# Reordering the attention-output sum-of-squares on ScalarE within the pair loop, with the matching semaphore bookkeeping on VectorE

A Trainium2 kernel in raw Bass, reviewed for correctness before it was run.

## The reference

~~~python
import math
import jax, jax.numpy as jnp
from jax import lax
import numpy as np
D_MODEL = 1024
BATCH = 1
SEQ = 512
DEPTH = 1
POOL_WINDOWS = (2, 4, 8, 16)
POOL_WIDTH = D_MODEL // 2
POOL_GROUP = POOL_WIDTH // len(POOL_WINDOWS)
ATTN_WIDTH = D_MODEL - POOL_WIDTH
HEAD_DIM = 64
N_HEADS = ATTN_WIDTH // HEAD_DIM
IN_WIDTH = POOL_WIDTH + 3 * ATTN_WIDTH
MOBA_BLOCK = 256
MOBA_TOP_K = 3
QUERY_CHUNK = 32
NUM_BUCKETS = 32
MAX_DISTANCE = 128
D_FF = 4 * D_MODEL
EPS = 1e-6
kernel_name = "hymba_pool_moba_sandwich_block"
def rmsnorm(x, g):
    xf = x.astype(jnp.float32)
    y = xf * lax.rsqrt(jnp.mean(xf * xf, axis=-1, keepdims=True) + EPS)
    return (y * g.astype(jnp.float32)).astype(x.dtype)
def t5_bucket(dist):
    n = jnp.maximum(dist, 0)
    max_exact = NUM_BUCKETS // 2
    n_safe = jnp.maximum(n, max_exact).astype(jnp.float32)
    large = max_exact + (jnp.log(n_safe / max_exact) / math.log(MAX_DISTANCE / max_exact)
                         * (NUM_BUCKETS - max_exact)).astype(jnp.int32)
    large = jnp.minimum(large, NUM_BUCKETS - 1)
    return jnp.where(n < max_exact, n, large)
def pool_mixer(u, w_pool, pool_scale):
    b, s, _ = u.shape
    uf = u.astype(jnp.float32).reshape(b, s, len(POOL_WINDOWS), POOL_GROUP)
    csum = jnp.cumsum(uf, axis=1)
    pos = jnp.arange(1, s + 1, dtype=jnp.float32)
    pooled = []
    for gi, w in enumerate(POOL_WINDOWS):
        c = csum[:, :, gi]
        prev = jnp.pad(c, ((0, 0), (w, 0), (0, 0)))[:, :s]
        cnt = jnp.minimum(pos, float(w))[None, :, None]
        pooled.append((c - prev) / cnt)
    mixed = (jnp.stack(pooled, axis=2) - uf).astype(u.dtype)
    y = jnp.einsum('bsgc,gcd->bsgd', mixed, w_pool).reshape(b, s, POOL_WIDTH)
    return y * pool_scale
def moba_attention(q, k, v, rel_bias):
    b, s, h, dh = q.shape
    n_blocks = -(-s // MOBA_BLOCK)
    s_pad = n_blocks * MOBA_BLOCK
    pad = ((0, 0), (0, s_pad - s), (0, 0), (0, 0))
    q, k, v = [jnp.pad(t, pad).transpose(0, 2, 1, 3) for t in (q, k, v)]
    scale = HEAD_DIM ** -0.5
    k_blocks = k.reshape(b, h, n_blocks, MOBA_BLOCK, dh)
    v_blocks = v.reshape(b, h, n_blocks, MOBA_BLOCK, dh)
    k_mean = jnp.mean(k_blocks.astype(jnp.float32), axis=3)
    gate = jnp.einsum('bhsd,bhnd->bhsn', q.astype(jnp.float32), k_mean)
    q_block = jnp.arange(s_pad) // MOBA_BLOCK
    past = jnp.arange(n_blocks)[None, :] < q_block[:, None]
    gate = jnp.where(past, gate, -jnp.inf)
    top_k = min(MOBA_TOP_K, n_blocks)
    _, sel = lax.top_k(gate, top_k)
    sel_valid = sel < q_block[:, None]
    n_chunks = s_pad // QUERY_CHUNK
    def to_chunks(t):
        t = t.reshape((b, h, n_chunks, QUERY_CHUNK) + t.shape[3:])
        return jnp.moveaxis(t, 2, 0)
    bias_table = rel_bias.T.astype(jnp.float32)
    bi = jnp.arange(b)[:, None, None, None]
    hi = jnp.arange(h)[None, :, None, None]
    offs = jnp.arange(MOBA_BLOCK)
    def chunk_attn(args):
        q_c, sel_c, valid_c, ci = args
        q_pos = ci * QUERY_CHUNK + jnp.arange(QUERY_CHUNK)
        k_sel = k_blocks[bi, hi, sel_c]
        v_sel = v_blocks[bi, hi, sel_c]
        s_sel = jnp.einsum('bhcd,bhcknd->bhckn', q_c, k_sel).astype(jnp.float32) * scale
        k_pos_sel = sel_c[..., None] * MOBA_BLOCK + offs
        s_sel = s_sel + bias_table[hi[..., None], t5_bucket(q_pos[:, None, None] - k_pos_sel)]
        s_sel = jnp.where(valid_c[..., None], s_sel, -jnp.inf)
        s_sel = s_sel.reshape(b, h, QUERY_CHUNK, top_k * MOBA_BLOCK)
        own = (ci * QUERY_CHUNK) // MOBA_BLOCK
        k_own = lax.dynamic_index_in_dim(k_blocks, own, axis=2, keepdims=False)
        v_own = lax.dynamic_index_in_dim(v_blocks, own, axis=2, keepdims=False)
        dist_own = q_pos[:, None] - (own * MOBA_BLOCK + offs)[None, :]
        s_own = (jnp.einsum('bhcd,bhnd->bhcn', q_c, k_own).astype(jnp.float32) * scale
                 + bias_table[:, t5_bucket(dist_own)][None])
        s_own = jnp.where(dist_own >= 0, s_own, -jnp.inf)
        p = jax.nn.softmax(jnp.concatenate([s_sel, s_own], axis=-1), axis=-1).astype(v.dtype)
        p_sel = p[..., :top_k * MOBA_BLOCK].reshape(b, h, QUERY_CHUNK, top_k, MOBA_BLOCK)
        p_own = p[..., top_k * MOBA_BLOCK:]
        return (jnp.einsum('bhckn,bhcknd->bhcd', p_sel, v_sel)
                + jnp.einsum('bhcn,bhnd->bhcd', p_own, v_own))
    out = lax.map(chunk_attn, (to_chunks(q), to_chunks(sel), to_chunks(sel_valid),
                               jnp.arange(n_chunks, dtype=jnp.int32)))
    out = jnp.moveaxis(out, 0, 2).reshape(b, h, s_pad, dh)[:, :, :s]
    return out.transpose(0, 2, 1, 3).reshape(b, s, h * dh)
def setup_inputs(seed: int = 0) -> dict:
    key = jax.random.key(seed)
    ks = jax.random.split(key, 16)
    L = DEPTH
    nrm = lambda k, shape, sc: jax.random.normal(k, shape, jnp.float32) * sc
    gain = lambda k, shape: 1.0 + 0.05 * jax.random.normal(k, shape, jnp.float32)
    return {
        "x": jax.random.normal(ks[0], (BATCH, SEQ, D_MODEL), jnp.float32),
        "g_mix_pre": gain(ks[1], (L, D_MODEL)),
        "w_in": nrm(ks[2], (L, D_MODEL, IN_WIDTH), D_MODEL ** -0.5),
        "w_pool": nrm(ks[3], (L, len(POOL_WINDOWS), POOL_GROUP, POOL_GROUP), POOL_GROUP ** -0.5),
        "pool_scale": 1.0 + 0.1 * jax.random.normal(ks[4], (L, POOL_WIDTH), jnp.float32),
        "rel_bias": nrm(ks[5], (NUM_BUCKETS, N_HEADS), 0.5),
        "g_pool_out": gain(ks[6], (L, POOL_WIDTH)),
        "g_attn_out": gain(ks[7], (L, ATTN_WIDTH)),
        "w_out": nrm(ks[8], (L, D_MODEL, D_MODEL), D_MODEL ** -0.5),
        "g_mix_post": gain(ks[9], (L, D_MODEL)),
        "g_mlp_pre": gain(ks[10], (L, D_MODEL)),
        "w_up": nrm(ks[11], (L, D_MODEL, D_FF), D_MODEL ** -0.5),
        "w_down": nrm(ks[12], (L, D_FF, D_MODEL), D_FF ** -0.5),
        "g_mlp_post": gain(ks[13], (L, D_MODEL)),
    }
def reference(x, g_mix_pre, w_in, w_pool, pool_scale, rel_bias, g_pool_out, g_attn_out,
              w_out, g_mix_post, g_mlp_pre, w_up, w_down, g_mlp_post):
    b, s, _ = x.shape
    for i in range(DEPTH):
        h = rmsnorm(x, g_mix_pre[i])
        z = h @ w_in[i]
        u, q, k, v = jnp.split(z, [POOL_WIDTH, POOL_WIDTH + ATTN_WIDTH,
                                   POOL_WIDTH + 2 * ATTN_WIDTH], axis=-1)
        y_pool = rmsnorm(pool_mixer(u, w_pool[i], pool_scale[i]), g_pool_out[i])
        y_attn = moba_attention(q.reshape(b, s, N_HEADS, HEAD_DIM),
                                k.reshape(b, s, N_HEADS, HEAD_DIM),
                                v.reshape(b, s, N_HEADS, HEAD_DIM), rel_bias)
        y_attn = rmsnorm(y_attn, g_attn_out[i])
        mix = jnp.concatenate([y_pool, y_attn], axis=-1) @ w_out[i]
        x = x + rmsnorm(mix, g_mix_post[i])
        h = rmsnorm(x, g_mlp_pre[i])
        ff = jnp.square(jax.nn.relu(h @ w_up[i])) @ w_down[i]
        x = x + rmsnorm(ff, g_mlp_post[i])
    return x
_drawn_inputs = setup_inputs
def setup_inputs(seed=0):
    import zlib
    import numpy as np
    out = dict(_drawn_inputs(seed))
    spreads = {}
    factors = {}
    for name, (base, spread) in spreads.items():
        noise = np.random.default_rng([zlib.crc32(name.encode()), seed]).standard_normal(out[name].shape)
        drawn = base * np.exp(spread * noise) if base else spread * noise
        out[name] = __import__('jax').numpy.asarray(drawn.astype(out[name].dtype))
    for name, factor in factors.items():
        out[name] = (out[name] * factor).astype(out[name].dtype)
    return out
~~~

## The kernel before

This version passed the check below.

Parts that the change does not touch are left out, as marked.

~~~python
from contextlib import ExitStack
import concourse.bass as bass
from concourse import mybir
F32 = mybir.dt.float32
F16 = mybir.dt.float16
ALU = mybir.AluOpType
ACT = mybir.ActivationFunctionType
AX = mybir.AxisListType.X
ds = bass.ds
P = 128
SEQ, D = 512, 1024
NT = SEQ // P
KC = D // P
HALF = 512
POOL_W = D // 2
WINDOWS = (2, 4, 8, 16)
NG = len(WINDOWS)
PAD = max(WINDOWS)
HD = 64
NPAIR = POOL_W // P
STEPS = 2 * NT
D_FF = 4 * D
NF = D_FF // P
BUCKETS = 32
NEAR = 2 * P
SPAN = 3 * P
WS = 32.0
EPS = 1e-6
MASKED = -1e30
UNIT = 1024
RAW = 4
SLOT_V = 0
SLOT_Q, SLOT_K, SLOT_U = 4, 5, 6
U_ORDER = (3, 0, 1, 2)
SLOT_YA, SLOT_YP = 0, 4
SLOT_SQ = 2
SLOT_MIX = (7, 8, 10, 11)
D_WO, D_UP = 8, 12
ND = NF // 2
def loads_until(d):
    return sum(32 if 2 <= e < D_WO else 16 for e in range(d % RAW, d + 1, RAW))
def hybrid_layer(nc, x, w_in, w_pool, pool_scale, rel_bias, g_mix_pre, g_pool_out, g_attn_out,
                 w_out, g_mix_post, g_mlp_pre, w_up, w_down, g_mlp_post, bucket_rows, edge_table, out):
    ctx = ExitStack()
    with ctx:
        def sb(name, shape, dt=F32):
            return ctx.enter_context(nc.sbuf_tensor(name, shape, dt))
        def sem(name):
            return ctx.enter_context(nc.semaphore(name))
# ... lines 50 to 87 left out
        u_pad, win_a, win_b = (scr[:, 3072 + 528 * n:3600 + 528 * n] for n in range(3))
        y_tok = scr[:, 4656:5168].rearrange("p (t n) -> p t n", t=NT)
        junk1 = scr[:, 5168:5680]
        xs2 = [scr[:, 0:1024], scr[:, 1024:2048]]
        row_mix_post, row_mlp_pre, junk2, row_mlp_post = (scr[:, 2048 + 1024 * n:3072 + 1024 * n] for n in range(4))
# ... lines 93 to 96 left out
        neg_max, row_sum, row_inv = stat[:, 8:12], stat[:, 12:16], stat[:, 16:20]
        ss_attn = stat[:, 20:36]
        r_branches, r_pool, r_attn = stat[:, 36:44], stat[:, 36:40], stat[:, 40:44]
        ss_mix, r_mix, ss_x1, r_x1 = stat[:, 44:48], stat[:, 48:52], stat[:, 52:56], stat[:, 56:60]
# ... lines 101 to 104 left out
        bank = [ctx.enter_context(nc.psum_tensor(f"bank{i}", [P, HALF], F32)) for i in range(8)]
        S, PT, O, J = bank[0:2], bank[2:4], bank[4:6], bank[6:8]
        q_psum = J[1][:]
        q_reversed = bass.AP(q_psum.tensor, q_psum.offset + P - 1, [list(q_psum.ap[0]), [P, NT], [-1, P]])
        rows_dram = nc.dram_tensor("diag_rows_dram", (8, SPAN), F32, kind="Internal").ap()
# ... lines 110 to 126 left out
        table_loaded, pad_ready = sem("table_loaded"), sem("pad_ready")
        score_mm, biased, max_ready, exp_done, pT_mm, pT_hi, pT_lo, inv_ready, pv_mm, y_normed = (
            sem(n) for n in ("score_mm", "biased", "max_ready", "exp_done", "pT_mm", "pT_hi", "pT_lo",
                             "inv_ready", "pv_mm", "y_normed"))
        y_squared, yT_mm, yT_hi, yT_lo = (sem(n) for n in ("y_squared", "yT_mm", "yT_hi", "yT_lo"))
        pm_mm, pm_sq, pm_hi, pm_lo, branch_ss_mm, branch_ss, attn_ss = (
            sem(n) for n in ("pm_mm", "pm_sq", "pm_hi", "pm_lo", "branch_ss_mm", "branch_ss", "attn_ss"))
# ... lines 134 to 150 left out
        def _(sp):
# ... lines 152 to 165 left out
            columns = []
            for n in range(NPAIR):
                columns += [POOL_W + n * P, 2 * POOL_W + n * P, U_ORDER[n] * P]
            for d in range(2, D_WO):
# ... lines 170 to 193 left out
            with sp.Fori(0, ND // RAW) as i:
                for s in range(RAW):
                    sp.wait_ge(split_lo, i * RAW + (D_UP + s - RAW + 1))
                    sp.dma_start(raw[:, s, :].rearrange("p (c n) -> p c n", n=2 * P),
                                 w_up_chunks[:, :, ds(i * (RAW * 2 * P) + s * 2 * P, 2 * P)]).then_inc(raw_in[s], 16)
            with sp.Fori(0, ND // RAW) as i:
                for s in range(RAW):
                    sp.wait_ge(split_lo, i * RAW + (D_UP + ND + s - RAW + 1))
                    sp.dma_start(raw[:, s, :].rearrange("p (c n) -> p c n", n=D),
                                 w_down_chunks[:, ds(i * (2 * RAW) + 2 * s, 2), :]).then_inc(raw_in[s], 16)
            for t in range(NT):
                for h in range(2):
# ... lines 206 to 211 left out
        def _(pool):
# ... lines 213 to 227 left out
            link(nc.gpsimd.memset(nhalf[:], -0.5))
            pool.sem_inc(pool_const, 1)
            def rsqrt(dst, src, n, scale, eps):
                v = shifted[:, used[0]:used[0] + n]
# ... lines 232 to 299 left out
            act.wait_ge(raw_in[d % RAW], i * 16 + loads_until(d))
            nc.scalar.activation(split_dst(d, 0), raw_halves(d), ACT.Copy, scale=WS).then_inc(split_hi, 1)
        def split_lo_op(dve, d, i=0):
            dve.wait_ge(split_hi, i * RAW + (d + 1))
            nc.vector.scalar_tensor_tensor(out=split_dst(d, 1), in0=raw_halves(d), scalar=WS, in1=split_dst(d, 0),
                                           op0=ALU.mult, op1=ALU.subtract).then_inc(split_lo, 1)
        def wo_raw(p):
            return raw_flat[:, ds(p * (2 * UNIT), 2 * UNIT)].rearrange("p (s n) -> p s n", s=2)
        def wo_dst(p, part):
            return wo_flat[:, ds(p * (4 * UNIT), 4 * UNIT)].rearrange("p (s a n) -> p s a n", s=2, a=2)[:, :, part, :]
        @block.scalar
        def _(act):
            act.dma_start(pre_rows, g_mix_pre.rearrange("a (c n) -> (a c) n", n=P)).then_inc(pre_in, 16)
            act.wait_ge(pool_const, 1)
            nc.scalar.activation(junk0[:, 0:1], ones[:], ACT.Square).then_inc(table_loaded, 1)
            act.wait_ge(table_loaded, 1)
            for t in range(NT):
                act.wait_ge(x_in[t], 16)
                if t >= 1:
                    act.wait_ge(x_squared, t)
                nc.scalar.activation(junk0, x_tok[:, t, :], ACT.Square,
                                     accum_out=ss_x[:, t:t + 1]).then_inc(x_squared, 1)
            def first_split_hi(unit, cols):
                return nc.scalar.activation(big[:, unit, 0, cols], raw_halves(0)[:, unit, cols], ACT.Copy, scale=WS)
            def input_hi(chunks):
                for c in chunks:
                    act.wait_ge(xT_mm, c + 1)
                    nc.scalar.activation(hT[:, 0, c, :], bank[c][:], ACT.Copy, scale=pre_gain(c)).then_inc(hT_hi, 1)
            act.wait_ge(raw_in[0], 16)
            first_split_hi(0, slice(0, HALF)).then_inc(first_hi, 1)
            input_hi(range(0, 4))
            first_split_hi(0, slice(HALF, UNIT)).then_inc(first_hi, 1)
            first_split_hi(1, slice(0, UNIT)).then_inc(split_hi, 1)
            input_hi(range(4, KC))
            for d in range(1, D_WO):
                split_hi_op(act, d)
            act.wait_ge(const_in, 16 * 10)
            nc.scalar.activation(wp[:, 0:NG * P], wp_raw, ACT.Copy,
                                 scale=WS).then_inc(wp_hi, 1)
            for t in range(NT):
                act.wait_ge(v_mm, t + 1)
                nc.scalar.activation(v_hi[:, t, :], bank[t][:], ACT.Copy, scale=1 / WS).then_inc(v_hi_done, 1)
            def qk_parts(p):
                act.wait_ge(qk_proj, 2 * p + 2)
                nc.scalar.activation(kT[:, 0, :], J[0][:], ACT.Copy, scale=1 / WS).then_inc(qk_hi, 1)
                nc.scalar.activation(by_tile(qT[:, 0, :]), q_reversed, ACT.Copy, scale=1 / WS / 8).then_inc(qk_hi, 1)
            def exp_step(p, s):
                n = (s % NT + 1) * P
                act.wait_ge(max_ready, p * STEPS + (s + 1))
                if s >= 2:
                    act.wait_ge(pT_mm, p * STEPS + (s - 1))
                c = s % 4
                nc.scalar.activation(prob[s % 2][:, 0:n], S[s % 2][:, 0:n], ACT.Exp, bias=neg_max[:, c:c + 1],
                                     accum_out=row_sum[:, c:c + 1]).then_inc(exp_done, 1)
            def pool_branch_hi(p, src):
                act.wait_ge(pm_mm, p + 1)
                nc.scalar.activation(sq_pool[:, ds(p * SEQ, SEQ)], src[:], ACT.Square,
                                     scale=vecs[:, ds(p + 3 * NG, 1)]).then_inc(pm_sq, 1)
                nc.scalar.activation(flat[:, ds(p * UNIT + SLOT_YP * 2 * UNIT, SEQ)], src[:], ACT.Copy,
                                     scale=vecs[:, ds(p + 4 * NG, 1)]).then_inc(pm_hi, 1)
            def pair(p, last):
                exp_step(p, 0)
                act.wait_ge(u_mm, p + 1)
                nc.scalar.activation(u_pad[:, PAD:], O[0][:], ACT.Copy, scale=1 / WS).then_inc(u_copied, 1)
                for s in range(STEPS):
                    n = (s % NT + 1) * P
                    act.wait_ge(pT_mm, p * STEPS + (s + 1))
                    if s >= 2:
                        act.wait_ge(pv_mm, p * STEPS + (s - 1))
                    nc.scalar.activation(pT[s % 2][:, 0, 0:n], PT[s % 2][:, 0:n], ACT.Copy).then_inc(pT_hi, 1)
                    if s + 1 < STEPS:
                        exp_step(p, s + 1)
                    if s == 5:
                        act.wait_ge(pooled, p + 1)
                        nc.scalar.activation(flat[:, ds((p * 3 + SLOT_U) * (2 * UNIT), SEQ)], win_a[:, PAD:],
                                             ACT.Copy).then_inc(mixed_hi, 1)
                if last:
                    pool_branch_hi(p, S[0])
                else:
                    nc.scalar.activation(wo_dst(p, 0), wo_raw(p), ACT.Copy, scale=WS).then_inc(split_hi, 1)
                    act.wait_ge(score_mm, p * STEPS + STEPS)
                    qk_parts(p + 1)
                act.wait_ge(y_normed, p * STEPS + STEPS)
                for t in range(NT):
                    ins = nc.scalar.activation(junk1[:, t * P:(t + 1) * P], y_tok[:, t, :], ACT.Square,
                                               accum_out=ss_attn[:, ds(p * NT + t, 1)])
                ins.then_inc(y_squared, 1)
                act.wait_ge(yT_mm, p + 1)
                y_chunk = flat[:, ds(p * UNIT, SEQ)]
                nc.scalar.activation(y_chunk, PT[0][:], ACT.Copy,
                                     scale=vecs[:, ds(p + 2 * NG, 1)]).then_inc(yT_hi, 1)
                if not last:
                    pool_branch_hi(p, O[1])
                act.wait_ge(y_squared, p + 1)
            qk_parts(0)
            for d in range(D_WO, D_WO + NPAIR - 1):
                act.wait_ge(raw_in[d % RAW], loads_until(d))
            with act.Fori(0, NPAIR - 1) as p:
                pair(p, False)
            pair(NPAIR - 1, True)
            act.wait_ge(mixed_ready, NG)
            for row, gain in ((row_mix_post, g_mix_post), (row_mlp_pre, g_mlp_pre), (row_mlp_post, g_mlp_post)):
                act.dma_start(row, bass.AP(gain.tensor, gain.offset, [[0, P], [1, D]])).then_inc(late_rows_in, 16)
            for d in range(D_UP - 1, D_UP + 2):
                if d == D_UP - 1:
                    act.wait_ge(wp_lo, 1)
                    act.wait_ge(vec_ready, 3)
                    act.wait_ge(rows_out, 16)
                split_hi_op(act, d)
            def pool_share(t):
                for h in range(2):
                    act.wait_ge(outp_mm, 2 * t + h + 1)
                    nc.scalar.activation(mix(t)[:, h * HALF:(h + 1) * HALF], out_bank("pool", t, h)[:], ACT.Copy,
                                         scale=r_pool[:, t:t + 1]).then_inc(outp_scaled, 1)
            def mix_square(t):
                act.wait_ge(mix_ready, 2 * (t + 1))
                if t >= 1:
                    act.wait_ge(x1_squared, t)
                nc.scalar.activation(junk2, mix(t), ACT.Square, accum_out=ss_mix[:, t:t + 1]).then_inc(mix_squared, 1)
            def x1_square(t):
                act.wait_ge(x1_ready, t + 1)
                act.wait_ge(mix_squared, t + 1)
                nc.scalar.activation(junk2, x_tok[:, t, :], ACT.Square,
                                     accum_out=ss_x1[:, t:t + 1]).then_inc(x1_squared, 1)
            def input2_hi(t):
                for h in range(2):
                    act.wait_ge(x1T_mm, 2 * t + h + 1)
                    nc.scalar.activation(hT[:, 0, 4 * h:4 * h + 4, t * P:(t + 1) * P],
                                         J[h][:].rearrange("p (c n) -> p c n", n=P), ACT.Copy).then_inc(h2_hi, 1)
            act.wait_ge(branch_r_ready, 1)
            pool_share(0)
            pool_share(1)
            mix_square(0)
            x1_square(0)
            mix_square(1)
            x1_square(1)
            pool_share(2)
            input2_hi(0)
            input2_hi(1)
            mix_square(2)
            pool_share(3)
            x1_square(2)
            input2_hi(2)
            mix_square(3)
            x1_square(3)
            input2_hi(3)
            with act.Fori(0, ND // RAW) as i:
                for dd in range(RAW):
                    for e in range(2):
                        j = 2 * dd + e
                        act.wait_ge(up_mm, i * (2 * RAW) + (j + 1))
                        if j >= 2:
                            act.wait_ge(sq_done, i * (2 * RAW) + (j - 1))
                        nc.scalar.activation(relu[j % 2], bank[j % 4][:], ACT.Relu, scale=1 / WS).then_inc(relu_done, 1)
                        act.wait_ge(relu_done, i * (2 * RAW) + (j + 1))
                        nc.scalar.activation(flat[:, ds(i * (2 * RAW * UNIT) + j * UNIT, SEQ)], relu[j % 2],
                                             ACT.Square).then_inc(a_hi, 1)
                    split_hi_op(act, D_UP + 2 + dd, i)
                act.wait_ge(sq_done, i * (2 * RAW) + 2 * RAW)
            with act.Fori(0, ND // RAW - 1) as i:
                for dd in range(RAW):
                    act.wait_ge(down_mm, i * RAW + (dd + 1))
                    split_hi_op(act, D_UP + ND + 2 + dd, i)
            act.wait_ge(down_mm, ND - RAW + 1)
            split_hi_op(act, D_UP + 2 * ND - 2)
            split_hi_op(act, D_UP + 2 * ND - 1)
            for t in range(NT):
                for h in range(2):
                    act.wait_ge(ff_done, 2 * t + h + 1)
                    if 2 * t + h:
                        act.wait_ge(ff_squared, 2 * t + h)
                    nc.scalar.activation(junk2[:, 0:HALF], bank[2 * t + h][:], ACT.Square,
                                         accum_out=ss_ff[:, 2 * t + h:2 * t + h + 1]).then_inc(ff_squared, 1)
        @block.vector
        def _(dve):
            dve.sem_inc(yT_lo, 1)
            dve.sem_inc(pm_lo, 1)
            dve.wait_ge(gain_mm, 1)
            nc.vector.tensor_copy(vecs[:, 5 * NG:5 * NG + KC], bank[7][:, 0:KC]).then_inc(gain_ready, 1)
            for t in range(NT):
                dve.wait_ge(rx_ready, t + 1)
                nc.vector.tensor_scalar(xs[t], x_tok[:, t, :], r_x[:, t:t + 1], None, ALU.mult).then_inc(xs_ready, 1)
            dve.wait_ge(gain_ready, 1)
            def input_lo(chunks):
                for c in chunks:
                    dve.wait_ge(hT_hi, c + 1)
                    nc.vector.scalar_tensor_tensor(out=hT[:, 1, c, :], in0=bank[c][:], scalar=pre_gain(c), in1=hT[:, 0, c, :],
                                                   op0=ALU.mult, op1=ALU.subtract).then_inc(hT_lo, 1)
            def first_split_lo(unit, cols):
                return nc.vector.scalar_tensor_tensor(out=big[:, unit, 1, cols], in0=raw_halves(0)[:, unit, cols], scalar=WS,
                                                      in1=big[:, unit, 0, cols], op0=ALU.mult, op1=ALU.subtract)
            dve.wait_ge(first_hi, 1)
            first_split_lo(0, slice(0, HALF)).then_inc(first_lo, 1)
            input_lo(range(0, 4))
            dve.wait_ge(first_hi, 2)
            first_split_lo(0, slice(HALF, UNIT)).then_inc(first_lo, 1)
            dve.wait_ge(split_hi, 1)
            first_split_lo(1, slice(0, UNIT)).then_inc(split_lo, 1)
            input_lo(range(4, KC))
            split_lo_op(dve, 1)
            split_lo_op(dve, 2)
            dve.wait_ge(diag_mm, 1)
            nc.vector.tensor_copy(diag_row, bank[4][0:8, 0:SPAN]).then_inc(diag_copied, 1)
            dve.wait_ge(vec_mm, 1)
            nc.vector.tensor_copy(vecs[:, 0:3 * NG], bank[5][:, 0:3 * NG]).then_inc(vec_ready, 1)
            dve.wait_ge(vec_ready, 1)
            nc.vector.tensor_scalar(vecs[:, 3 * NG:4 * NG], vecs[:, 0:NG], 1 / WS, None, ALU.mult).then_inc(vec_ready, 1)
            dve.wait_ge(vec_ready, 2)
            nc.vector.tensor_tensor(vecs[:, 4 * NG:5 * NG], vecs[:, 3 * NG:4 * NG], vecs[:, NG:2 * NG],
                                    ALU.mult).then_inc(vec_ready, 1)
            nc.vector.memset(u_pad[:, 0:PAD], 0.0).then_inc(pad_ready, 1)
            for d in range(3, D_WO):
                split_lo_op(dve, d)
            for t in range(NT):
                dve.wait_ge(v_hi_done, t + 1)
                nc.vector.scalar_tensor_tensor(out=v_lo[:, t, :], in0=bank[t][:], scalar=1 / WS, in1=v_hi[:, t, :],
                                               op0=ALU.mult, op1=ALU.subtract).then_inc(v_lo_done, 1)
            def qk_parts(p):
                dve.wait_ge(qk_hi, 2 * p + 1)
                nc.vector.scalar_tensor_tensor(out=kT[:, 1, :], in0=J[0][:], scalar=1 / WS, in1=kT[:, 0, :],
                                               op0=ALU.mult, op1=ALU.subtract).then_inc(qk_lo, 1)
                dve.wait_ge(qk_hi, 2 * p + 2)
                nc.vector.scalar_tensor_tensor(out=by_tile(qT[:, 1, :]), in0=q_reversed, scalar=1 / WS / 8,
                                               in1=by_tile(qT[:, 0, :]), op0=ALU.mult,
                                               op1=ALU.subtract).then_inc(qk_lo, 1)
            def max_step(p, s):
                i, h, b = s % NT, s // NT, s % 2
                n = (i + 1) * P
                near = min(NEAR, n)
                dve.wait_ge(score_mm, p * STEPS + (s + 1))
                nc.vector.tensor_tensor(S[b][:, n - near:n], S[b][:, n - near:n],
                                        bias[:, ds(p * (2 * NEAR) + (h * NEAR + NEAR - near), near)],
                                        ALU.add).then_inc(biased, 1)
                dve.wait_ge(biased, p * STEPS + (s + 1))
                c = s % 4
                nc.vector.tensor_reduce(neg_max[:, c:c + 1], S[b][:, 0:n], AX, ALU.max,
                                        negate=True).then_inc(max_ready, 1)
            def norm_step(p, s):
                i, h = s % NT, s // NT
                c = s % 4
                dve.wait_ge(pv_mm, p * STEPS + (s + 1))
                dve.wait_ge(inv_ready, p * STEPS + (s + 1))
                nc.vector.tensor_scalar(y_tok[:, i, h * HD:(h + 1) * HD], O[s % 2][:, 0:HD], row_inv[:, c:c + 1],
                                        None, ALU.mult).then_inc(y_normed, 1)
            def pool_branch_lo(p, src):
                dve.wait_ge(pm_sq, p + 1)
                dve.wait_ge(pm_hi, p + 1)
                place = p * UNIT + SLOT_YP * 2 * UNIT
                nc.vector.scalar_tensor_tensor(out=flat[:, ds(place + SEQ, SEQ)], in0=src[:],
                                               scalar=vecs[:, ds(p + 4 * NG, 1)], in1=flat[:, ds(place, SEQ)],
                                               op0=ALU.mult, op1=ALU.subtract).then_inc(pm_lo, 1)
            def pair(p, last):
                max_step(p, 0)
                for s in range(STEPS):
                    if s + 1 < STEPS:
                        max_step(p, s + 1)
                    n = (s % NT + 1) * P
                    c = s % 4
                    dve.wait_ge(exp_done, p * STEPS + (s + 1))
                    nc.vector.reciprocal(row_inv[:, c:c + 1], row_sum[:, c:c + 1]).then_inc(inv_ready, 1)
                    dve.wait_ge(pT_hi, p * STEPS + (s + 1))
                    nc.vector.tensor_tensor(pT[s % 2][:, 1, 0:n], PT[s % 2][:, 0:n], pT[s % 2][:, 0, 0:n],
                                            ALU.subtract).then_inc(pT_lo, 1)
                    if s >= 1:
                        norm_step(p, s - 1)
                    if s == 4:
                        dve.wait_ge(window_ready, p + 1)
                        nc.vector.scalar_tensor_tensor(out=win_a[:, PAD:], in0=win_a[:, PAD:],
                                                       scalar=edges[:, ds(p + NG * PAD, 1)], in1=u_pad[:, PAD:],
                                                       op0=ALU.mult, op1=ALU.subtract).then_inc(pooled, 1)
                    if s == 6:
                        dve.wait_ge(mixed_hi, p + 1)
                        place = (p * 3 + SLOT_U) * (2 * UNIT)
                        nc.vector.tensor_tensor(flat[:, ds(place + SEQ, SEQ)], win_a[:, PAD:],
                                                flat[:, ds(place, SEQ)], ALU.subtract).then_inc(mixed_ready, 1)
                if not last:
                    qk_parts(p + 1)
                norm_step(p, STEPS - 1)
                if not last:
                    dve.wait_ge(split_hi, p + (D_WO + 1))
                    nc.vector.scalar_tensor_tensor(out=wo_dst(p, 1), in0=wo_raw(p), scalar=WS, in1=wo_dst(p, 0),
                                                   op0=ALU.mult, op1=ALU.subtract).then_inc(split_lo, 1)
                else:
                    pool_branch_lo(p, S[0])
                dve.wait_ge(yT_hi, p + 1)
                dve.wait_ge(y_squared, p + 1)
                nc.vector.scalar_tensor_tensor(out=flat[:, ds(p * UNIT + SEQ, SEQ)], in0=PT[0][:],
                                               scalar=vecs[:, ds(p + 2 * NG, 1)], in1=flat[:, ds(p * UNIT, SEQ)],
                                               op0=ALU.mult, op1=ALU.subtract).then_inc(yT_lo, 1)
                if not last:
                    pool_branch_lo(p, O[1])
            qk_parts(0)
            dve.wait_ge(bias_in, 16)
            with dve.Fori(0, NPAIR - 1) as p:
                pair(p, False)
            pair(NPAIR - 1, True)
            dve.wait_ge(y_squared, NPAIR)
            nc.vector.tensor_reduce(ss_attn_sum, ss_attn.rearrange("p (c t) -> p t c", c=NPAIR), AX,
                                    ALU.add).then_inc(attn_ss, 1)
            split_lo_op(dve, D_UP - 1)
            dve.wait_ge(branch_ss_mm, 1)
            nc.vector.tensor_copy(ss_branches, S[1][:, 0:2 * NT]).then_inc(branch_ss, 1)
            split_lo_op(dve, D_UP)
            split_lo_op(dve, D_UP + 1)
            dve.wait_ge(branch_r_ready, 1)
            dve.wait_ge(late_rows_in, 16 * 3)
            def add_shares(t):
                for h in range(2):
                    dve.wait_ge(outa_mm, 2 * t + h + 1)
                    dve.wait_ge(outp_scaled, 2 * t + h + 1)
                    m = mix(t)[:, h * HALF:(h + 1) * HALF]
                    nc.vector.scalar_tensor_tensor(out=m, in0=out_bank("attn", t, h)[:], scalar=r_attn[:, t:t + 1],
                                                   in1=m, op0=ALU.mult, op1=ALU.add).then_inc(mix_ready, 1)
            def residual(t):
                dve.wait_ge(rm_ready, t + 1)
                nc.vector.scalar_tensor_tensor(out=mix(t), in0=mix(t), scalar=r_mix[:, t:t + 1], in1=row_mix_post,
                                               op0=ALU.mult, op1=ALU.mult).then_inc(mix_scaled, 1)
                dve.wait_ge(mix_scaled, t + 1)
                nc.vector.tensor_tensor(x_tok[:, t, :], x_tok[:, t, :], mix(t), ALU.add).then_inc(x1_ready, 1)
            def norm_x1(t):
                dve.wait_ge(r1_ready, t + 1)
                if t >= 2:
                    dve.wait_ge(x1T_mm, 2 * (t - 1))
                nc.vector.scalar_tensor_tensor(out=xs2[t % 2], in0=x_tok[:, t, :], scalar=r_x1[:, t:t + 1],
                                               in1=row_mlp_pre, op0=ALU.mult, op1=ALU.mult).then_inc(xs2_ready, 1)
            def input2_lo(t):
                for h in range(2):
                    dve.wait_ge(h2_hi, 2 * t + h + 1)
                    nc.vector.tensor_tensor(hT[:, 1, 4 * h:4 * h + 4, t * P:(t + 1) * P],
                                            J[h][:].rearrange("p (c n) -> p c n", n=P),
                                            hT[:, 0, 4 * h:4 * h + 4, t * P:(t + 1) * P],
                                            ALU.subtract).then_inc(h2_lo, 1)
            add_shares(0)
            residual(0)
            add_shares(1)
            norm_x1(0)
            residual(1)
            input2_lo(0)
            norm_x1(1)
            add_shares(2)
            input2_lo(1)
            residual(2)
            norm_x1(2)
            add_shares(3)
            input2_lo(2)
            residual(3)
            norm_x1(3)
            input2_lo(3)
            with dve.Fori(0, ND // RAW) as i:
                for dd in range(RAW):
                    for e in range(2):
                        j = 2 * dd + e
                        dve.wait_ge(relu_done, i * (2 * RAW) + (j + 1))
                        if j >= 2:
                            dve.wait_ge(a_lo, i * (2 * RAW) + (j - 1))
                        nc.vector.tensor_tensor(squared[j % 2], relu[j % 2], relu[j % 2], ALU.mult).then_inc(sq_done, 1)
                        dve.wait_ge(sq_done, i * (2 * RAW) + (j + 1))
                        dve.wait_ge(a_hi, i * (2 * RAW) + (j + 1))
                        nc.vector.tensor_tensor(flat[:, ds(i * (2 * RAW * UNIT) + (j * UNIT + SEQ), SEQ)],
                                                squared[j % 2],
                                                flat[:, ds(i * (2 * RAW * UNIT) + j * UNIT, SEQ)],
                                                ALU.subtract).then_inc(a_lo, 1)
                    split_lo_op(dve, D_UP + 2 + dd, i)
                dve.wait_ge(a_lo, i * (2 * RAW) + 2 * RAW)
            with dve.Fori(0, ND // RAW - 1) as i:
                for dd in range(RAW):
                    split_lo_op(dve, D_UP + ND + 2 + dd, i)
            for dd in range(2):
                split_lo_op(dve, D_UP + 2 * ND - 2 + dd)
            for t in range(NT):
                halves = [slice(h * HALF, (h + 1) * HALF) for h in range(2)]
                if t >= 2:
                    dve.wait_ge(y_stored[t - 2], 32)
                for h in range(2):
                    dve.wait_ge(ff_squared, 2 * t + h + 1)
                    nc.vector.tensor_tensor(y_out[t % 2][:, halves[h]], bank[2 * t + h][:], row_mlp_post[:, halves[h]],
                                            ALU.mult).then_inc(ff_scaled, 1)
                dve.wait_ge(ff_scaled, 2 * t + 2)
                dve.wait_ge(rf_ready, t + 1)
# ... lines 679 to 683 left out
        def _(pe):
# ... lines 685 to 714 left out
            def project(dst, slot, chunks):
                for c in chunks:
                    ins = passes(dst, flat[:, ds(slot * (2 * UNIT) + c * P, P)],
                                 flat[:, ds(slot * (2 * UNIT) + (UNIT + c * P), P)],
                                 hT[:, 0, c, :], hT[:, 1, c, :], c == 0, c == KC - 1)
                return ins
            def scores(p, s):
                i, h, b = s % NT, s // NT, s % 2
                n = (i + 1) * P
                if s >= 2:
                    pe.wait_ge(exp_done, p * STEPS + (s - 1))
                rows = slice(h * HD, (h + 1) * HD)
                passes(S[b][:, 0:n], qT[rows, 0, i * P:(i + 1) * P], qT[rows, 1, i * P:(i + 1) * P],
                       kT[rows, 0, 0:n], kT[rows, 1, 0:n], True, True).then_inc(score_mm, 1)
            def transpose_probs(p, s):
                pe.wait_ge(exp_done, p * STEPS + (s + 1))
                if s == 0:
                    pe.wait_ge(yT_lo, p + 1)
# ... lines 733 to 736 left out
            def outputs(p, s):
                i, h, b = s % NT, s // NT, s % 2
                pe.wait_ge(pT_lo, p * STEPS + (s + 1))
                if s >= 2:
                    pe.wait_ge(y_normed, p * STEPS + (s - 1))
                for j in range(i + 1):
                    cols = ds(p * P + h * HD, HD)
                    ins = passes(O[b][:, 0:HD], pT[b][:, 0, j * P:(j + 1) * P], pT[b][:, 1, j * P:(j + 1) * P],
                                 v_hi[:, j, cols], v_lo[:, j, cols], j == 0, j == i)
# ... lines 746 to 754 left out
            def pool_product(p, dst):
                pe.wait_ge(mixed_ready, p + 1)
                place = (p * 3 + SLOT_U) * (2 * UNIT)
                passes(dst[:], wp[:, ds(p * P, P)], wp[:, ds(p * P + NG * P, P)], flat[:, ds(place, SEQ)],
                       flat[:, ds(place + SEQ, SEQ)], True, True).then_inc(pm_mm, 1)
            def out_chunks(i, chunks):
                br, t, h = out_groups[i]
# ... lines 762 to 768 left out
            def pair(p, last):
# ... lines 770 to 773 left out
                transpose_probs(p, 0)
                for s in range(STEPS):
                    if s + 2 < STEPS:
                        scores(p, s + 2)
                    if s + 1 < STEPS:
                        transpose_probs(p, s + 1)
                    if not last:
                        fill(p, s)
                    elif s < 6:
                        if s == 4:
                            pe.wait_ge(pm_lo, NG)
                        out_chunks(s % 2, [s // 2])
                    elif s == STEPS - 1:
                        pool_product(p, S[0])
                    if s == 1:
# ... lines 789 to 792 left out
                if not last:
                    pe.wait_ge(y_normed, p * STEPS + (STEPS - 1))
                    project(O[0][:], p * 3 + (SLOT_U + 3), range(0, 4))
                pe.wait_ge(y_normed, p * STEPS + STEPS)
                for t in range(NT):
                    ins = nc.tensor.transpose(PT[0][:, t * P:(t + 1) * P], y_tok[:, t, :], reverse[:])
                ins.then_inc(yT_mm, 1)
                if not last:
# ... lines 801 to 808 left out
            pe.wait_ge(wp_lo, 1)
            with pe.Fori(0, NPAIR - 1) as p:
                pair(p, False)
            pair(NPAIR - 1, True)
            def transpose_x1(t):
                pe.wait_ge(xs2_ready, t + 1)
# ... lines 815 to 824 left out
            for i in range(4):
                out_chunks(i, [NG - 1])
                if i == 1:
# ... lines 828 to 831 left out
                    nc.tensor.matmul(S[1][:, NT:2 * NT], reverse[:], ss_attn_sum, start=True,
                                     stop=True).then_inc(branch_ss_mm, 1)
            pe.wait_ge(yT_lo, NPAIR + 1)
            for i in range(4, len(out_groups)):
                br, t, h = out_groups[i]
# ... lines 837 to 880 left out
            def down(j, w, tiles, halves=(0, 1)):
                for t in tiles:
                    for h in halves:
                        for part_a, part_w in ((0, 0), (0, 1), (1, 0)):
                            ins = nc.tensor.matmul(bank[2 * t + h][:],
                                                   flat[:, ds(j * UNIT + (part_a * SEQ + t * P), P)],
                                                   w[:, part_w, h * HALF:(h + 1) * HALF], start=False,
                                                   stop=False, skip_group_check=True)
# ... lines 889 to 908 left out
_INS = ['x', 'w_in', 'w_pool', 'pool_scale', 'rel_bias', 'g_mix_pre', 'g_pool_out', 'g_attn_out', 'w_out',
# ... lines 910 to 924 left out
def kernel(**inputs):
# ... lines 926 to 932 left out
    for name, a in [(n, inputs[n]) for n in _INS] + [("bucket_rows", rows), ("edge_table", edges)]:
        a = _np.ascontiguousarray(a)
        arrays[f"in_{name}_dram"] = a
        args.append(nc.dram_tensor(f"in_{name}_dram", a.shape, _mybir.dt.from_np(a.dtype), kind="ExternalInput").ap())
    args.append(nc.dram_tensor("out_0_dram", (1, SEQ, D), _mybir.dt.float32, kind="ExternalOutput").ap())
# ... lines 938 to 941 left out
~~~

## The change

The four squares that feed the attention RMS norm move from the middle of ScalarE's pair tail to its end. The evacuation of the transposed attention output and the pool-branch evacuation therefore no longer queue behind them. VectorE no longer waits for the squares before its low-part subtraction. It waits only before `y_tok` is first overwritten in the next pair, and `y_squared` is seeded with one increment so that the same `p + 1` wait serves the first trip.

~~~diff
--- before.py
+++ after.py
@@ -378,27 +378,27 @@
                 else:
                     nc.scalar.activation(wo_dst(p, 0), wo_raw(p), ACT.Copy, scale=WS).then_inc(split_hi, 1)
                     act.wait_ge(score_mm, p * STEPS + STEPS)
                     qk_parts(p + 1)
-                act.wait_ge(y_normed, p * STEPS + STEPS)
-                for t in range(NT):
-                    ins = nc.scalar.activation(junk1[:, t * P:(t + 1) * P], y_tok[:, t, :], ACT.Square,
-                                               accum_out=ss_attn[:, ds(p * NT + t, 1)])
-                ins.then_inc(y_squared, 1)
                 act.wait_ge(yT_mm, p + 1)
                 y_chunk = flat[:, ds(p * UNIT, SEQ)]
                 nc.scalar.activation(y_chunk, PT[0][:], ACT.Copy,
                                      scale=vecs[:, ds(p + 2 * NG, 1)]).then_inc(yT_hi, 1)
                 if not last:
                     pool_branch_hi(p, O[1])
                 act.wait_ge(y_squared, p + 1)
+                for t in range(NT):
+                    ins = nc.scalar.activation(junk1[:, t * P:(t + 1) * P], y_tok[:, t, :], ACT.Square,
+                                               accum_out=ss_attn[:, ds(p * NT + t, 1)])
+                ins.then_inc(y_squared, 1)
             qk_parts(0)
             for d in range(D_WO, D_WO + NPAIR - 1):
                 act.wait_ge(raw_in[d % RAW], loads_until(d))
             with act.Fori(0, NPAIR - 1) as p:
                 pair(p, False)
             pair(NPAIR - 1, True)
             act.wait_ge(mixed_ready, NG)
+            act.wait_ge(y_squared, NPAIR + 1)
             for row, gain in ((row_mix_post, g_mix_post), (row_mlp_pre, g_mlp_pre), (row_mlp_post, g_mlp_post)):
                 act.dma_start(row, bass.AP(gain.tensor, gain.offset, [[0, P], [1, D]])).then_inc(late_rows_in, 16)
             for d in range(D_UP - 1, D_UP + 2):
                 if d == D_UP - 1:
@@ -473,8 +473,9 @@
         @block.vector
         def _(dve):
             dve.sem_inc(yT_lo, 1)
             dve.sem_inc(pm_lo, 1)
+            dve.sem_inc(y_squared, 1)
             dve.wait_ge(gain_mm, 1)
             nc.vector.tensor_copy(vecs[:, 5 * NG:5 * NG + KC], bank[7][:, 0:KC]).then_inc(gain_ready, 1)
             for t in range(NT):
                 dve.wait_ge(rx_ready, t + 1)
@@ -538,8 +539,10 @@
                 i, h = s % NT, s // NT
                 c = s % 4
                 dve.wait_ge(pv_mm, p * STEPS + (s + 1))
                 dve.wait_ge(inv_ready, p * STEPS + (s + 1))
+                if s == 0:
+                    dve.wait_ge(y_squared, p + 1)
                 nc.vector.tensor_scalar(y_tok[:, i, h * HD:(h + 1) * HD], O[s % 2][:, 0:HD], row_inv[:, c:c + 1],
                                         None, ALU.mult).then_inc(y_normed, 1)
             def pool_branch_lo(p, src):
                 dve.wait_ge(pm_sq, p + 1)
@@ -581,9 +584,8 @@
                                                    op0=ALU.mult, op1=ALU.subtract).then_inc(split_lo, 1)
                 else:
                     pool_branch_lo(p, S[0])
                 dve.wait_ge(yT_hi, p + 1)
-                dve.wait_ge(y_squared, p + 1)
                 nc.vector.scalar_tensor_tensor(out=flat[:, ds(p * UNIT + SEQ, SEQ)], in0=PT[0][:],
                                                scalar=vecs[:, ds(p + 2 * NG, 1)], in1=flat[:, ds(p * UNIT, SEQ)],
                                                op0=ALU.mult, op1=ALU.subtract).then_inc(yT_lo, 1)
                 if not last:
@@ -592,9 +594,9 @@
             dve.wait_ge(bias_in, 16)
             with dve.Fori(0, NPAIR - 1) as p:
                 pair(p, False)
             pair(NPAIR - 1, True)
-            dve.wait_ge(y_squared, NPAIR)
+            dve.wait_ge(y_squared, NPAIR + 1)
             nc.vector.tensor_reduce(ss_attn_sum, ss_attn.rearrange("p (c t) -> p t c", c=NPAIR), AX,
                                     ALU.add).then_inc(attn_ss, 1)
             split_lo_op(dve, D_UP - 1)
             dve.wait_ge(branch_ss_mm, 1)
~~~

## The check

The check is the build for the chip, then a run in the instruction-level simulator with its race detector on. The run must end, and the outputs must be finite and agree with the reference within bounds. The ways it can end:

A. it passes
B. a data race: two accesses to the same memory (SBUF, PSUM or DRAM) that nothing orders, a PSUM bank conflict among them
C. a semaphore race: a wait that different increments can meet, or an increment or clear that is not ordered with a wait and can change what the wait sees
D. deadlock or hang: instructions wait on each other for ever, whether the build finds the cycle, the simulator stops, or the run times out
E. NaN or inf turns up in an output or on the way
F. wrong values: finite, but they differ from the reference by more than the check allows
G. a read of memory that was never written or still holds another tile's data, or an access out of bounds
H. the build refuses the kernel: no space, an operand or instruction that the hardware rules do not allow, or a check of the builder such as low-precision accumulation
I. the chip stops the program with an error

## The review, before the run

**`y_tok`, squares reading data written by VectorE.** The direct wait on `y_normed` is gone from ScalarE. The squares now follow `act.wait_ge(yT_mm, p + 1)`. TensorE issues those transposes only after `pe.wait_ge(y_normed, p * STEPS + STEPS)`, and the increment sits on the last transpose. The order VectorE → TensorE → ScalarE holds transitively for all eight norm steps.

**`y_tok`, next pair overwriting it.** This is the riskiest hazard, because yT_lo no longer implies that the squares are done.
- The new guard is `if s == 0: dve.wait_ge(y_squared, p + 1)` in `norm_step`, ahead of the first write of the pair. Steps 1 to 7 follow it in program order.
- TensorE's reads of `y_tok` stay covered by VectorE's `yT_hi` wait, which follows `yT_mm`.

**`y_squared` counts.** VectorE adds 1 at the start and ScalarE adds 1 per pair.

| p | count at ScalarE's wait | wait | count after squares |
|---|---|---|---|
| 0 | 1 | 1 | 2 |
| 1 | 2 | 2 | 3 |
| 2 | 3 | 3 | 4 |
| 3 | 4 | 4 | 5 |

- VectorE at step 0 of pair p needs p + 1, which is the seed plus the squares of pairs 0 to p − 1.
- Both final waits ask for `NPAIR + 1` = 5, the full total.

**Two engines increment one semaphore.** ScalarE's first increment follows its own wait for 1, which only VectorE's seed can satisfy. The increments are therefore totally ordered.
- VectorE's wait for p + 1 cannot see a later increment. The squares of pair p need `yT_mm`, which needs all of pair p's norm steps, including the one behind that wait.

**Deadlock.** VectorE at `norm_step(p + 1, 0)` waits for squares that come after `pool_branch_hi(p, O[1])`.
- VectorE passed `pm_sq` and `pm_hi` for that pair in `pool_branch_lo`, so ScalarE is already past that point.
- Only a satisfied `y_squared` wait and four activations remain. Neither depends on pair p + 1.
- In the last pair, `pool_branch_hi(p, S[0])` still precedes the `yT_mm` wait as before, so no cycle appears.

**`junk1` and late DMAs.** `junk1` is `scr[:, 5168:5680]`.
- `row_mlp_post` is `scr[:, 5120:6144]`, so its DMA overwrites `junk1` and the tail of `y_tok` (4656:5168).
- The added `act.wait_ge(y_squared, NPAIR + 1)` stands before all three row DMAs and closes this.
- `junk2` (4096:5120) also overlaps `y_tok`, but it is written only by later ScalarE work after the same wait.
- Between trips, the relocated `y_squared` wait completes the previous squares before `junk1` is rewritten.

**`ss_attn`.** Each trip fills columns p·4 to p·4 + 3, giving 16 distinct columns. The reduction follows VectorE's wait for 5, so all are written. The increment sits on the fourth square of an in-order engine, as before.

**PSUM.** The squares touch only SBUF. On PT[0], ScalarE reads after `yT_mm`, VectorE reads after `yT_hi`, and the next TensorE write waits for `yT_lo`. O[1] still goes through `pm_mm`, `pm_sq`, `pm_hi` and `pm_lo`. Dropping `y_squared` from the low-part op removes no bank ordering.

**Other ScalarE work crossing the moved block.** `exp_step(p + 1, 0)` may now issue while squares are in flight. It writes `prob` and `row_sum`, which are disjoint from `junk1`, `y_tok` and `ss_attn`.

**Build and numerics.** Shapes, dtypes, scales and summation order are unchanged. The register expressions in the waits already existed in these loops.

**Least trusted place.** The seed shifts every absolute threshold on `y_squared` by one, so an unshown waiter left at the old value would pass one trip early. All visible waits are adjusted. TensorE writes no SBUF, and the overlapping `scr` views that are shown are covered, so no unshown waiter looks needed.

Chances: A 90%, B 4%, C 2%, D 2%, E 0.3%, F 1%, G 0.3%, H 0.3%, I 0.1%.

Forecast: A.

## The result

The version passed the check.

## An earlier try

An earlier version of this change failed with a data race:

~~~text
RaceCondition: Single-core race (core 0)
WRITE(scr) without proper synchronization with prior op READ(scr) which is Activation instruction #140, but this WRITE is only synchronized with Activation instructions through #133. The current op is SDMA packets on HWDGE queue of Activation (qActDynamicHW) engines 0,1,2,3,4,5,6,7,8,9,10,11,12,13,14,15 (#3 on engine 0).
Prior Instruction I-661 : ACT Activation out=[dt.float32@scr_set+5552:[[6144, 128], [1, 128]], dt.float32@stat_set+35:[[112, 128], [1, 1]]] in=[dt.float32@scr_set+5040:[[6144, 128], [1, 128]], 0, 1, 0] func=ActivationFunctionType.Square  update:S[y_squared]++1
Current Instruction I-665 : ACT DMACopy out=[dt.float32@scr_set+5120:[[6144, 128], [1, 1024]]] in=[dt.float32@in_g_mlp_post_dram_set:[[0, 128], [1, 1024]]] queue=qActDynamicHW mode=Copy oob_is_err=True cce_op=AluOpType.bypass single_packet=False ant_dge_precooked=True  update:S[late_rows_in]+=16
~~~

From that version to this one:

~~~diff
--- before.py
+++ after.py
@@ -391,18 +391,19 @@
                                                accum_out=ss_attn[:, ds(p * NT + t, 1)])
                 ins.then_inc(y_squared, 1)
             qk_parts(0)
             for d in range(D_WO, D_WO + NPAIR - 1):
                 act.wait_ge(raw_in[d % RAW], loads_until(d))
             with act.Fori(0, NPAIR - 1) as p:
                 pair(p, False)
             pair(NPAIR - 1, True)
             act.wait_ge(mixed_ready, NG)
+            act.wait_ge(y_squared, NPAIR + 1)
             for row, gain in ((row_mix_post, g_mix_post), (row_mlp_pre, g_mlp_pre), (row_mlp_post, g_mlp_post)):
                 act.dma_start(row, bass.AP(gain.tensor, gain.offset, [[0, P], [1, D]])).then_inc(late_rows_in, 16)
             for d in range(D_UP - 1, D_UP + 2):
                 if d == D_UP - 1:
                     act.wait_ge(wp_lo, 1)
                     act.wait_ge(vec_ready, 3)
                     act.wait_ge(rows_out, 16)
                 split_hi_op(act, d)
             def pool_share(t):
~~~

## Which parts matter

Each of these was run through the same check:

- the change without its part at lines 382 to 386 (from `act.wait_ge(y_normed, p * STEPS + STEPS)`) of the kernel before: failed with a data race ("RaceCondition: Single-core race (core 0) / WRITE(scr) without proper synchronization with prior op WRITE(scr) which is Activation instruction #53, but this WRITE is only synchronized with Activation instructions through #52. / Prior Instruction I-537 : ACT Activation out=[dt.float32@scr_set+5168:[[6144, 128], [1, 128]], dt.float32@stat_set:R[Activation_tmp_535][[112, 128], [1, 1]]] in=[dt.float32@scr_set+4656:[[6144, 128], [1, 128]], 0, 1, 0] func=ActivationFunctionType.Square ")
- the change without its part at lines 394 to 394 (from `qk_parts(0)`) of the kernel before: deadlocked ("DeadlockException: Deadlock detected! / simulate(): machine quiescent with 14 timeline(s) still parked — deadlock: /   core 0 I-1009: parked on SemWait { wait: SyncWait { sync_type: semaphore, id: 161, ant_name: Some("y_squared"), wait_mode: sem_ge_reg, wait_value: None, wait_reg: Some("DVE_tmp_1006") }, receive_overhead_ns: 7 }")
- the change without its part at lines 585 to 596 (from `dve.wait_ge(y_squared, p + 1)`) of the kernel before: read memory that it had not written, or went out of bounds ("RuntimeError: Attempt to read data for sbuf tensor stat (id: 21) accessed memory that's partially uninitialized")

## Why

The change moves the four squares to the end of ScalarE's pair tail and shifts the `y_squared` count by a seed of one. It holds because each order the old position gave is restored by a wait.

**Late row DMAs against the last squares.** This is the place an earlier try got wrong.
- `row_mlp_post` is `scr[:, 5120:6144]`. `junk1` is 5168 to 5680, and the last quarter of `y_tok` is 5040 to 5168.
- In the moved order, the last pair's `act.wait_ge(y_squared, p + 1)` stands before its squares and covers only earlier ones. Being next in ScalarE's program does not order a DMA behind an activation still in flight.
- In the earlier try ScalarE had no wait on `y_squared` after the last pair's squares. It raced between a square reading `scr_set+5040` and the DMA writing `scr_set+5120`.
- That version differs from this one only by `act.wait_ge(y_squared, NPAIR + 1)`. With that line, the check passes.

**`junk1` from one block of squares to the next.** Trip p waits for p + 1 before its squares. That count is the seed plus the squares of trips 0 to p − 1, so the previous block has completed.
- The run that kept the old block in the middle as well had two blocks per trip and twice the increments. On trip 0 the seed alone met the wait.
- It raced, write against write, with a square that writes `scr_set+5168`. The printed text does not show the second write; the second block of squares is the one that fits.

**Counts.** The increments are one seed, `dve.sem_inc(y_squared, 1)`, and one per pair, so the total is 5 for `NPAIR` = 4.
- ScalarE's waits are 1, 2, 3 and 4, each before that trip's increment.
- VectorE's waits in `norm_step` at `s == 0` are also 1, 2, 3 and 4. Both engines' final waits ask for 5.
- With the moved block left out, only the seed remains. Trip 0 asks for 1 and passes; trip 1 asks for 2 and cannot. The run deadlocked with VectorE parked on `y_squared` at a register-valued threshold, as the waits inside the loop have.
- Without the seed, ScalarE's wait for 1 would stand in front of the first increment on the same engine. VectorE's first `norm_step` would also park (not run).

**`ss_attn` into the reduction.** The reduction reads all 16 columns. The last four, columns 32 to 35 of `stat`, are written by the last pair.
- With the old VectorE lines kept, the wait before the reduction is `NPAIR` = 4. The seed and three pairs meet it.
- That run stopped on a partially uninitialized read of `stat`. The printed text does not name the reader; the reduction's read of those four columns is the one that fits. The reduction must wait for the last pair's squares, which `NPAIR + 1` counts.

**`y_tok` overwritten by the next pair.** `dve.wait_ge(y_squared, p + 1)` before the first `norm_step` orders this.
- A second order is readable in the code. VectorE has already waited for `exp_done` and `pT_hi` of the new pair's step 0, and ScalarE issues both after the previous pair's squares. If a later ScalarE increment covers earlier activations, the guard repeats an existing order.
- No run leaves that guard out alone, so its necessity is not settled.

**`y_tok` read by the squares.** The direct `y_normed` wait is gone. `act.wait_ge(yT_mm, p + 1)` replaces it, because TensorE transposes only after `pe.wait_ge(y_normed, p * STEPS + STEPS)`. The pass agrees with this; no run removes only that order.

No run above shows timings, so the evidence does not say whether the move saves time.

## On a chip

No run on a chip is shown. One increment on the fourth square stands for all four, so the code rests on ScalarE finishing activations in order. The Trainium skill's PSUM page calls ScalarE's queue strictly first-in first-out, but a simulator pass does not prove completion order or `accum_out` visibility on silicon.

## The review in hindsight

The forecast of A was right. The deciding steps were the `y_squared` table with the seed counted in, and the interval comparison of `row_mlp_post` (5120:6144) with `junk1` and the tail of `y_tok`. The review named the post-loop wait as what closes that overlap, and the earlier try raced exactly there. It also named the shifted threshold as the least trusted place, and the run with the old VectorE lines, which left a shown threshold at `NPAIR`, failed.

One step was right but could have gone further. The review called the next pair's overwrite of `y_tok` the riskiest hazard and credited only the new guard. It did not follow VectorE's waits on `exp_done` and `pT_hi` for the new pair, which stand before the first `norm_step` and come from ScalarE work issued after the squares. This does not change the forecast, and no run tests the guard alone.

## What to carry to other kernels

When a producer moves behind a wait that used to follow it, list everything the old wait covered, including DMAs issued after the loop into memory that overlaps its scratch. The same engine's program order does not hold such a DMA back: the earlier try raced there. When a semaphore is seeded, recount every absolute threshold on it; one left at the old value can be met early, and here the run with the old VectorE lines ended in an uninitialized read.
